# A change to a kernel

A Trainium2 kernel in Tile. Each change is traced through the code before it is run; then its result is given, and at the end why.

## The inputs

From the reference program:

~~~python
D_MODEL = 1024
BATCH = 1
SEQ = 512
DEPTH = 1
D_CONV = 1024
CONV_K = 31
D_RNN = 1280
LRU_HEADS = 16
LRU_BLOCK = D_RNN // LRU_HEADS
LRU_CONV_K = 4
LRU_C = 8.0
D_FF = ((int(math.ceil(8 * D_MODEL / 3)) + 255) // 256) * 256
IN_SPLITS = (2 * D_CONV, D_RNN, D_RNN, D_MODEL, D_MODEL)
D_IN = sum(IN_SPLITS)
EPS = 1e-6
D_FF_2 = 2816
N_MOD = 9
GLA_HEADS = 4
GLA_DK = D_MODEL // 2
GLA_DV = D_MODEL
GLA_HK = GLA_DK // GLA_HEADS
GLA_HV = GLA_DV // GLA_HEADS
GLA_RANK = 16
GLA_TAU = 16.0
GLA_CHUNK = 64
FOX_HEADS = 16
FOX_HD = D_MODEL // FOX_HEADS
FOX_W = FOX_HEADS * FOX_HD
Q_BLOCK = 128
SPLITS = (GLA_DK, GLA_DK, GLA_DV, GLA_RANK, GLA_DV, FOX_W, FOX_W, FOX_W, FOX_HEADS, D_MODEL, D_MODEL)
IN_COLS = 2 * GLA_DK + 2 * GLA_DV + GLA_RANK + 3 * FOX_W + FOX_HEADS + 2 * D_MODEL
_drawn_inputs = setup_inputs
def setup_inputs(seed=0):
    out = dict(first_inputs(seed))
    for name, value in second_inputs(seed + 1).items():
        if name != "x":
            out[name + "_2"] = value
    return out
def setup_inputs(seed=0):
    import zlib
    import numpy as np
    out = dict(_drawn_inputs(seed))
    spreads = {}
    factors = {'norm1_g': 4.742,
     'b_in': 2.683,
     'conv_dw_b': 10.443,
     'conv_ln_g': 28.54,
     'conv_ln_b': 29.64,
     'conv_b_out': 20.989,
     'lru_conv_b': 3.307,
     'lru_ba': 29.467,
     'lru_bx': 25.29,
     'norm2_g': 11.569,
     'norm_f_g': 2.668,
     'g_post_2': 3.064,
     'b_a_2': 4.912,
     'b_f_2': 52.408,
     'g_gla_2': 64.879,
     'w_pb_2': 4.3}
    for name, (base, spread) in spreads.items():
        noise = np.random.default_rng([zlib.crc32(name.encode()), seed]).standard_normal(out[name].shape)
        drawn = base * np.exp(spread * noise) if base else spread * noise
        out[name] = __import__('jax').numpy.asarray(drawn.astype(out[name].dtype))
    for name, factor in factors.items():
        out[name] = (out[name] * factor).astype(out[name].dtype)
    return out
~~~

## The kernel

This version passes the check below. Parts that the changes do not touch are left out, as marked.

~~~python
from collections import deque
from contextlib import ExitStack
import numpy as np
import concourse.bass as bass
import concourse.tile as tile
from concourse import mybir
from concourse.masks import make_identity
F32 = mybir.dt.float32
F32R = mybir.dt.float32r
BF16 = mybir.dt.bfloat16
U8 = mybir.dt.uint8
I32 = mybir.dt.int32
AF = mybir.ActivationFunctionType
ALU = mybir.AluOpType
AX = mybir.AxisListType
P = 128
T = 512
D = 1024
KT = D // P
NFF = 2816 // P
NRNN = 1280 // P
EPS = 1e-6
FULL = (0, T)
HALVES = ((0, T // 2), (T // 2, T))
_COLS = [
# ... lines 26 to 30 left out
COL = {}
# ... lines 32 to 35 left out
NCOL = _n
def lru_rows(m, k):
    return {m: (0, 0, 0), m - 1: (1, 0, 64), m + 1: (1, 64, 0)}[k]
def build(tc, I, O, dbg=None):
    nc = tc.nc
    ctx = ExitStack()
    PS = bass.MemoryType.PSUM
    cp = ctx.enter_context(tc.tile_pool(name="cp", bufs=1))
    wp = ctx.enter_context(tc.tile_pool(name="wp", bufs=1))
    sp = ctx.enter_context(tc.tile_pool(name="sp", bufs=1))
    ap = ctx.enter_context(tc.tile_pool(name="ap", bufs=1))
    pp = ctx.enter_context(tc.tile_pool(name="pp", bufs=1, space=PS))
    NA = 67
    NST, NHI, NLO = 5, 5, 5
    LA_D, LA_P = 4, 3
    NKEEP = {"w_mix_out": 3, "w_out": 3, "ffn_w2": 2}
    uid = [0]
    def nm(s):
        uid[0] += 1
        return f"{s}_{uid[0]}"
    def at(dt=F32, n="a"):
        return ap.tile([P, T], dt, tag="a", bufs=NA, name=nm(n))
    def small(w=4, n="s", dt=F32):
        return sp.tile([P, 8], dt, tag="s", bufs=24, name=nm(n))[:, :w]
    def pmm():
        return pp.tile([P, T], F32, tag="mm", bufs=3, name=nm("mm"))
    def pax():
        return pp.tile([P, T], F32, tag="ax", bufs=5, name=nm("ax"))
    act = nc.scalar.activation
    V = nc.vector
    G = nc.gpsimd
    mm = nc.tensor.matmul
    pcol = cp.tile([P, NCOL], F32, name="pcol")
    nc.gpsimd.dma_start(pcol, I["pcol"])
    def col(name, j=0, w=1):
        c = COL[name] + j
        return pcol[:, c:c + w]
    ident = cp.tile([P, P], F32, name="ident")
    make_identity(nc, ident)
    ones = cp.tile([P, P], F32, name="ones")
    G.memset(ones, 1.0)
    steps = []
    def add(units, fn, own=0.0, frac=1.0):
        us = sum(u[2] * u[3] / P * (0.647 * frac - 0.143) for u in units if u[0] == "w")
        steps.append((units, fn, us - own))
    def wunits(name, m, ktiles, cut):
        out, k = [], 0
        for c in cut:
            out.append(("w", I[name][m][:, k:k + c, :], c, P, (name, m, k)))
            k += c
        assert k == ktiles
        return out
    def split(src, hi, lo, eng=None):
        act(hi, src, AF.Copy)
        (eng or V).tensor_tensor(lo, src, hi, ALU.subtract)
    def mm3(out, whi, wlo, xh, xl, start, stop):
        mm(out, whi, xh, start=start, stop=False)
        mm(out, whi, xl, start=False, stop=False)
        mm(out, wlo, xh, start=False, stop=stop)
    def gemm(out, W, rhs, r=FULL, k0=0, K=None, M=P):
        K = len(rhs) if K is None else K
        k = k0
        for hi, lo, kc in W:
            for c in range(kc):
                h, l = rhs[k]
                mm3(out, hi[c][:, :M], lo[c][:, :M], h[:, r[0]:r[1]], l[:, r[0]:r[1]], k == 0, k == K - 1)
                k += 1
    bg = deque()
    credit = [0.0]
    NEXT = object()
    def later(us, fn):
        bg.append((us, fn))
    def runbg(us):
        credit[0] = min(credit[0] + us, 8.0)
        while bg and (bg[0] is NEXT or credit[0] >= 0.5 * bg[0][0]):
            it = bg.popleft()
            if it is NEXT:
                break
            credit[0] -= it[0]
            it[1]()
        if not bg:
            credit[0] = min(credit[0], 0.0)
    def flush(W=None):
        while bg:
            it = bg.popleft()
            if it is not NEXT:
                it[1]()
        credit[0] = 0.0
    deferred, now = [], [0]
    def defer(n, fn):
        deferred.append((now[0] + n, fn))
    def run_deferred(limit=None):
        due = [d for d in deferred if limit is None or d[0] <= limit]
        deferred[:] = [d for d in deferred if not (limit is None or d[0] <= limit)]
        for _, fn in due:
            fn()
    ones1 = ones[:, 0:1]
    def rstat(pc, accs, r):
        nt = (r[1] - r[0]) // P
        for i, acc in enumerate(accs):
            for j in range(nt):
                mm(pc[:, i * nt + j:i * nt + j + 1], acc[:, r[0] + P * j:r[0] + P * (j + 1)], ones1,
                   start=True, stop=True)
    def rsqrt(a, nt):
        y, t = small(nt), small(nt)
        V.tensor_scalar(t.bitcast(I32), a.bitcast(I32), 1, None, ALU.arith_shift_right)
        V.tensor_scalar(y.bitcast(I32), t.bitcast(I32), -1, 0x5F3759DF, ALU.mult, ALU.add)
        for _ in range(3):
            V.tensor_tensor(t, y, y, ALU.mult)
            V.scalar_tensor_tensor(t, t, -0.5, a, ALU.mult, ALU.mult)
            V.scalar_tensor_tensor(y, t, 1.5, y, ALU.add, ALU.mult)
        return y
    def bcast(y, nt):
        return bcast2(diag(y, nt), nt)
    def diag(y, nt):
        dg = at(n="dg").rearrange("p (n t) -> p n t", t=P)[:, :nt]
        V.tensor_tensor(dg, ident.unsqueeze(1).to_broadcast([P, nt, P]),
                        y.unsqueeze(2).to_broadcast([P, nt, P]), ALU.mult)
        return dg
    def bcast2(dg, nt):
        R = pax()
        mm(R[:, :nt * P], ones, dg.rearrange("p n t -> p (n t)"), start=True, stop=True)
        return R[:, :nt * P]
    def rms_diag(acc, r, scale=1.0 / D):
        nt = (r[1] - r[0]) // P
        pc = pax()
        rstat(pc, [acc], r)
        a = small(nt)
        V.tensor_scalar(a, pc[:, :nt], scale, EPS, ALU.mult, ALU.add)
        return diag(rsqrt(a, nt), nt)
    def rms_rows(acc, r, scale=1.0 / D):
        return bcast2(rms_diag(acc, r, scale), (r[1] - r[0]) // P)
    def sumsq(acc, src, r, first, scale=1.0, eng=None):
        eng = eng or V
        if first:
            act(acc[:, r[0]:r[1]], src, AF.Square, scale=scale)
        else:
            t = at(n="sq")
            act(t[:, r[0]:r[1]], src, AF.Square, scale=scale)
            eng.tensor_tensor(acc[:, r[0]:r[1]], acc[:, r[0]:r[1]], t[:, r[0]:r[1]], ALU.add)
    def pairs(n):
        return [(at(F32R, "hi"), at(F32R, "lo")) for _ in range(n)]
    def rs(t, r):
        return t[:, r[0]:r[1]]
    dcol = {}
    def derive(name, w, fn):
        t = cp.tile([P, w], F32, name="d_" + name)
        fn(t)
        dcol[name] = t
        return t
    def half(src, w):
        return lambda t: V.tensor_scalar(t, col(src, 0, w), 0.5, None, ALU.mult)
    derive("hb_in", 52, half("b_in", 52))
    derive("hdw", 8 * 31, half("conv_dw_w", 8 * 31))
    derive("hba", 10, half("lru_ba", 10))
    derive("hbx", 10, half("lru_bx", 10))
    def mk_decay(t):
        lam = col("lru_lambda", 0, 10)
        e, w, w2, s = (cp.tile([P, 10], F32, name=nm("lam")) for _ in range(4))
        act(e, lam, AF.Abs)
        act(e, e, AF.Exp, scale=-1.0)
        V.tensor_scalar(w, e, 2.0, None, ALU.add)
        V.reciprocal(w, w)
        V.tensor_tensor(w, w, e, ALU.mult)
        V.tensor_tensor(w2, w, w, ALU.mult)
        V.tensor_scalar(s, w2, 1.0 / 17, 1.0 / 15, ALU.mult, ALU.add)
        for n in (13, 11, 9, 7, 5, 3, 1):
            V.tensor_tensor(s, s, w2, ALU.mult)
            V.tensor_scalar(s, s, 1.0 / n, None, ALU.add)
        V.tensor_tensor(s, s, w, ALU.mult)
        V.tensor_scalar(e, lam, -1.0, 0.0, ALU.mult, ALU.max)
        V.scalar_tensor_tensor(s, s, 2.0, e, ALU.mult, ALU.add)
        V.tensor_scalar(t, s, -4.0, None, ALU.mult)
    derive("ndec", 10, mk_decay)
    ndec = dcol["ndec"]
    pdec = derive("pdec", 10, lambda t: V.tensor_scalar(t, ndec, -1.0, None, ALU.mult))
    mods = cp.tile([P, 72], F32, name="mods")
    crow = cp.tile([P, D], F32, name="crow")
    gp = cp.tile([P, 24], F32, name="gp")
    gq = cp.tile([P, 24], F32, name="gq")
    gfp = cp.tile([P, 8], F32, name="gfp")
    ada = {"n": 0}
    def ada_step():
        n = ada["n"]
        if n >= 72:
            return
        ada["n"] += 1
        def fn(W):
            w = W[0][:, 0]
            if n == 0:
                ada["c"] = crow
                nc.gpsimd.dma_start(crow, I["c_2"].partition_broadcast(P))
                act(crow, crow, AF.Silu)
            V.scalar_tensor_tensor(w, w, 1.0, crow, ALU.mult, ALU.mult, accum_out=mods[:, n:n + 1])
        add([("raw", I["w_ada"][n], 1, D)], fn, own=1.2)
    X = [at(n=f"x{m}") for m in range(KT)]
    for m in range(KT):
        nc.sync.dma_start(X[m], I["x"][m])
    H = {}
    def start_norm(W):
        acc = at(n="acc")
        for m in range(KT):
            sumsq(acc, X[m], FULL, m == 0)
        R = rms_rows(acc, FULL)
        H["h"] = pairs(KT)
        for m in range(KT):
            t = at(n="ht")
            V.scalar_tensor_tensor(t, X[m], col("norm1_g", m), R, ALU.mult, ALU.mult)
            split(t, *H["h"][m])
    add([], start_norm)
    def delay(acc, u, d, w, b, first=False):
        if d == 0:
            V.tensor_scalar(acc, u, w, b, ALU.mult, ALU.add)
        elif first:
            V.memset(acc[:, 0:d], 0.0)
            V.tensor_scalar(acc[:, d:], u[:, :T - d], w, None, ALU.mult)
        else:
            V.scalar_tensor_tensor(acc[:, d:], u[:, :T - d], w, acc[:, d:], ALU.mult, ALU.add)
    CV = [None] * KT
    def glu_step(m):
        st = {}
        def fa(W):
            pa = pmm()
            gemm(pa, W, H["h"])
            st["a"] = at(n="ga")
            act(st["a"], pa, AF.Identity, bias=col("b_in", m))
        def fg(W):
            pg = pmm()
            gemm(pg, W, H["h"])
            u = at(n="th")
            act(u, pg, AF.Tanh, bias=dcol["hb_in"][:, 8 + m:9 + m], scale=0.5)
            V.scalar_tensor_tensor(u, u, 1.0, st["a"], ALU.add, ALU.mult)
            cv = {}
            def taps(d0, d1):
                def f():
                    if d0 == 0:
                        cv["p"] = [pax(), pax()]
                    for d in range(d0, d1):
                        w = dcol["hdw"][:, m * 31 + 30 - d:m * 31 + 31 - d]
                        acc = cv["p"][d % 2]
                        delay(acc, u, d, w, col("conv_dw_b", m), first=d < 2)
                return f
            def total():
                CV[m] = at(n="cv")
                act(CV[m], cv["p"][0], AF.Copy)
                V.tensor_tensor(CV[m], CV[m], cv["p"][1], ALU.add)
            for d in range(0, 31, 4):
                later(2.6, taps(d, min(31, d + 4)))
            later(0.6, total)
            later(0.0, lambda: conv_sum(m))
        add(wunits("w_in", m, KT, [8]), fa)
        add(wunits("w_in", 8 + m, KT, [8]), fg, own=0.6)
    def conv_sum(m):
        if m == 1:
            H["cs"] = at(n="lnm")
            G.tensor_tensor(H["cs"], CV[0], CV[1], ALU.add)
        elif m > 1:
            G.tensor_tensor(H["cs"], H["cs"], CV[m], ALU.add)
    XB = [None] * NRNN
    XBP = [None] * NRNN
    XBN = [None] * NRNN
    def rx_step(j):
        def fn(W):
            pz = pmm()
            gemm(pz, W, H["h"])
            z, xb = at(n="rx"), at(n="xb")
            act(z, pz, AF.Identity, bias=col("b_in", 16 + j))
            for d in range(4):
                delay(xb, z, d, col("lru_conv_w", j * 4 + 3 - d), col("lru_conv_b", j))
            XB[j] = xb
            def parts():
                XBP[j] = (at(F32R, "xbh"), at(F32R, "xbl"))
                split(xb, *XBP[j])
            def sides(m):
                XBN[m] = (at(F32R, "xnh"), at(F32R, "xnl"))
                for q in range(2):
                    for k in (m - 1, m + 1):
                        if m // 5 == k // 5:
                            _, to, fr = lru_rows(m % 5, k % 5)
                            act(XBN[m][q][to:to + 64], XBP[k][q][fr:fr + 64], AF.Copy)
            defer(2, parts)
            for m in (j - 1, j) if j % 5 == 4 else (j - 1,) if j % 5 else ():
                defer(3, lambda m=m: sides(m))
        add(wunits("w_in", 16 + j, KT, [8]), fn, own=2.7)
    GT = {}
    def gate_step(g, m):
        j = g * 5 + m
        side = slice(64 if m == 0 else 0, 64 if m == 4 else P)
        def fn(W):
            (hi, lo, kc), = W
            for q, nmq in ((0, "hba"), (1, "hbx")):
                pg = pmm()
                mm3(pg, hi[2 * q], lo[2 * q], *XBP[j], True, False)
                xh, xl = (t[side] for t in XBN[j])
                mm3(pg, hi[2 * q + 1][side], lo[2 * q + 1][side], xh, xl, False, True)
                th = at(n="gt")
                act(th, pg, AF.Tanh, bias=dcol[nmq][:, j:j + 1], scale=0.5)
                GT[q, j] = th
            r, ith = GT[0, j], GT[1, j]
            tt = at(n="tt")
            act(tt, r, AF.Tanh, bias=pdec[:, j:j + 1], scale=pdec[:, j:j + 1])
            act(r, r, AF.Exp, bias=ndec[:, j:j + 1], scale=ndec[:, j:j + 1])
            a2 = at(n="a2")
            act(a2, r, AF.Square)
            V.scalar_tensor_tensor(tt, a2, 1.0, tt, ALU.add, ALU.mult)
            V.scalar_tensor_tensor(XB[j], ith, 1.0, XB[j], ALU.add, ALU.mult)
            GT[2, j] = tt
        add([("w", I["lru_w"][j], 4, P)], fn, own=1.2)
    def scan_step(g):
        def fn(W):
            for m in range(5):
                j = g * 5 + m
                act(GT[2, j], GT[2, j], AF.Sqrt, scale=0.25)
            for m in range(5):
                j = g * 5 + m
                V.tensor_tensor(XB[j], XB[j], GT[2, j], ALU.mult)
                V.tensor_tensor_scan(XB[j], GT[0, j], XB[j], 0.0, ALU.mult, ALU.add)
        add([], fn, own=6.0)
    HB = [None] * NRNN
    def rg_step(j):
        def fn(W):
            pz = pmm()
            gemm(pz, W, H["h"])
            ge = at(n="ge")
            act(ge, pz, AF.Gelu_apprx_tanh, bias=col("b_in", 26 + j))
            V.tensor_tensor(ge, ge, XB[j], ALU.mult)
            HB[j] = (at(F32R, "hbh"), at(F32R, "hbl"))
            split(ge, *HB[j])
        add(wunits("w_in", 26 + j, KT, [8]), fn, own=1.2)
    pool_steps = [len(steps) + 4, 0]
    for it in "g0 r0 r1 r2 g1 r3 r4 g2 a0 r5 a1 g3 a2 r6 a3 r7 a4 r8 r9 s0 g4 b0 g5 b1 g6 b2 g7 b3 q0 b4 q1 q2 s1 q3 q4 q5 q6 q7 q8 q9".split():
        n = int(it[1])
        {"g": glu_step, "r": rx_step, "q": rg_step, "s": scan_step, "a": lambda m: gate_step(0, m),
         "b": lambda m: gate_step(1, m)}[it[0]](n)
    YB = [None] * KT
    def yb_step(m):
        st = {}
        def fz(W):
            pz = pmm()
            gemm(pz, W, H["h"])
            th = at(n="thb")
            act(th, pz, AF.Tanh, bias=dcol["hb_in"][:, 44 + m:45 + m], scale=0.5)
            st["th"] = th
        def fy(W):
            py = pmm()
            gemm(py, W, HB)
            V.scalar_tensor_tensor(st["th"], st["th"], 1.0, py, ALU.add, ALU.mult)
            YB[m] = st["th"]
        add(wunits("w_in", 44 + m, KT, [8]), fz)
        add(wunits("lru_w_out", m, NRNN, [5, 5]), fy, own=0.6)
        if m >= 8:
            ada_step()
    U2 = []
    def ln_mean():
        pc = pax()
        rstat(pc, [H["cs"]], FULL)
        y = small(4)
        V.tensor_scalar(y, pc[:, :4], 1.0 / D, None, ALU.mult)
        H["mean"] = bcast(y, 4)
        H["lnv"] = at(n="lnv")
    def ln_var(m):
        V.tensor_tensor(CV[m], CV[m], H["mean"], ALU.subtract)
        sumsq(H["lnv"], CV[m], FULL, m == 0)
    def ln_rstd():
        H["lnr"] = rms_rows(H["lnv"], FULL)
    def ln_out(m):
        V.tensor_tensor(CV[m], CV[m], H["lnr"], ALU.mult)
        act(CV[m], CV[m], AF.Silu, bias=col("conv_ln_b", m), scale=col("conv_ln_g", m))
        U2.append((at(F32R, "u2h"), at(F32R, "u2l")))
        split(CV[m], *U2[m])
    def ln_push(W):
        later(0.9, ln_mean)
        for m in range(KT):
            later(1.2, lambda m=m: ln_var(m))
        later(3.0, ln_rstd)
        for m in range(KT):
            later(1.2, lambda m=m: ln_out(m))
    for m in range(KT):
        yb_step(m)
        if m == 0:
            add([], ln_push)
    M1, TA = [], [None] * KT
    def ga_step(m):
        def fn(W):
            pz = pmm()
            gemm(pz, W, H["h"])
            TA[m] = at(n="tha")
            act(TA[m], pz, AF.Tanh, bias=dcol["hb_in"][:, 36 + m:37 + m], scale=0.5)
        add(wunits("w_in", 36 + m, KT, [8]), fn)
    def ya_step(m):
        def fn(W):
            py = pmm()
            gemm(py, W, U2)
            y = at(n="ya")
            act(y, py, AF.Identity, bias=col("conv_b_out", m))
            V.scalar_tensor_tensor(y, TA[m], 1.0, y, ALU.add, ALU.mult)
            V.tensor_tensor(y, y, YB[m], ALU.add)
            hi, lo = at(F32R, "m1h"), at(F32R, "m1l")
            act(hi, y, AF.Copy, scale=0.5)
            V.scalar_tensor_tensor(lo, y, 0.5, hi, ALU.mult, ALU.subtract)
            M1.append((hi, lo))
        add(wunits("conv_w_out", m, KT, [8]), fn, own=1.8)
        ada_step()
    pool_steps[1] = len(steps)
    for m in range(KT):
        ga_step(m)
    ln_steps = pool_steps[1] - 20, len(steps)
    add([], flush)
    for m in range(KT):
        ya_step(m)
    def frac(r):
        return (r[1] - r[0]) / T
    def product(name, src, cuts, done, ms, r, own, back=False, between=None):
        st = {}
        K = sum(cuts)
        todo = []
        k0 = 0
        for c in cuts:
            todo += [(m, k0, c) for m in ms]
            k0 += c
        if back:
            todo.reverse()
        count = {m: 0 for m in ms}
        for m, k0, c in todo:
            count[m] += 1
            n = count[m]
            def fn(W, m=m, k0=k0, c=c, n=n):
                if n == 1:
                    st[m] = pmm()
                (hi, lo, _), = W
                for k in range(c):
                    h, l = src[k0 + k]
                    mm3(rs(st[m], r), hi[k], lo[k], rs(h, r), rs(l, r), n == 1 and k == 0,
                        n == len(cuts) and k == c - 1)
                if n == len(cuts):
                    done(rs(st[m], r), m, r)
            add([("w", I[name][m][:, k0:k0 + c, :], c, P, (name, m, k0))], fn, frac=frac(r),
                own=own if n == len(cuts) else 0.0)
            if between:
                between()
    def boundary(name, src, cuts, done, nfull, epi, first_half=None, between=None):
        for m in range(nfull):
            product(name, src, cuts, done, [m], FULL, 0.6, between=between)
        last = list(range(nfull, KT))
        product(name, src, cuts, done, last, HALVES[0], 0.34)
        add([], lambda W: bg.extend(epi(HALVES[0])))
        product(name, src, cuts, done, last, HALVES[1], 0.34, back=True)
        add([], flush)
        add([], lambda W: bg.extend(epi(HALVES[1])))
        if first_half:
            first_half(HALVES[0])
        add([], flush)
    def acc_sumsq(key, src, m, r, scale=1.0):
        if key not in H:
            H[key] = at(n="acc")
            H[key, "seen"] = set()
        seen = H[key, "seen"]
        first = all(t not in seen for t in range(r[0], r[1], T // 2))
        seen.update(range(r[0], r[1], T // 2))
        sumsq(H[key], src, r, first, scale=scale)
    def mix_done(ps, m, r):
        V.tensor_tensor(rs(X[m], r), rs(X[m], r), ps, ALU.add)
        acc_sumsq("acc", rs(X[m], r), m, r)
    def normed(r, R, pre):
        def grp(m0):
            def f():
                ts = []
                for m in range(m0, m0 + 4):
                    t = at(n="ht")
                    pre(m, rs(t, r), R[0])
                    ts.append(t)
                for m in range(m0, m0 + 4):
                    post_split(m, rs(ts[m - m0], r), r)
            return f
        return [(3.3, grp(0)), (3.3, grp(4))]
    SH = [None]
    def post_split(m, t, r):
        h, l = H["h"][m]
        h, l = rs(h, r), rs(l, r)
        if SH[0] is None:
            split(t, h, l)
        else:
            sh = SH[0](m)
            act(h, t, AF.Identity, bias=sh)
            V.scalar_tensor_tensor(l, t, sh, h, ALU.add, ALU.subtract)
    def n2_half(r):
        R = [None]
        def f0():
            if r[0] == 0:
                H["h"] = M1
            R[0] = rms_rows(H["acc"], r)
        def pre(m, t, R):
            V.scalar_tensor_tensor(t, rs(X[m], r), col("norm2_g", m), R, ALU.mult, ALU.mult)
        def end():
            if r[1] == T:
                del H["acc"]
                SH[0] = lambda m: mods[:, m:m + 1]
        return [(1.3, f0)] + normed(r, R, pre) + [(0.0, end)]
    CUT22 = [8, 7, 7]
    NH = 6
    NF = 4
    def ffn_pair(u, PF, j, r, back=False, between=None):
        st = {}
        def fin():
            s = rs(st["s"], r)
            V.tensor_tensor(s, s, rs(st["u"], r), ALU.mult)
            if j >= len(PF):
                PF.append((at(F32R, "pfh"), at(F32R, "pfl")))
            h, l = PF[j]
            split(s, rs(h, r), rs(l, r))
        def fg(W):
            pg = pmm()
            gemm(rs(pg, r), W, H["h"], r)
            st["s"] = at(n="fs")
            act(rs(st["s"], r), rs(pg, r), AF.Silu)
            if back:
                fin()
        def fu(W):
            st["u"] = pmm()
            gemm(rs(st["u"], r), W, H["h"], r)
            if not back:
                fin()
        ug, uu = u(j)
        two = [(ug, fg), (uu, fu)]
        for i, (w, f) in enumerate(two[::-1] if back else two):
            add([w], f, frac=frac(r), own=1.2 * frac(r) if i else 0.0)
            if between:
                between()
    def ffn_first(u, PF):
        def f(r):
            for j in range(NH):
                ffn_pair(u, PF, j, r) if r[0] == 0 else ffn_pair(u, PF, NH - 1 - j, r, True)
        return f
    def ffn_rest(u, PF, between=None):
        ffn_first(u, PF)(HALVES[1])
        for j in range(NH, NFF):
            ffn_pair(u, PF, j, FULL, between=between)
# ... lines 573 to 577 left out
    def ada_between():
        H["ada"] = H.get("ada", 0.0) + 1.75
        while H["ada"] >= 1.0:
            H["ada"] -= 1.0
            ada_step()
    ffn_rest(u1, PF1, ada_between)
    def mods_done(W):
        V.tensor_tensor(mods, mods, col("b_ada_2", 0, 72), ALU.add)
        for i in range(3):
            c = slice(8 * i, 8 * i + 8)
            V.scalar_tensor_tensor(gp[:, c], mods[:, 24 * i + 8:24 * i + 16], 1.0, col("g_pre_2", 8 * i, 8),
                                   ALU.add, ALU.mult)
            V.scalar_tensor_tensor(gq[:, c], mods[:, 24 * i + 16:24 * i + 24], 0.5 if i != 1 else 1.0,
                                   col("g_post_2", 8 * i, 8), ALU.mult, ALU.mult)
        V.tensor_tensor(gfp, gp[:, 0:8], col("norm_f_g", 0, 8), ALU.mult)
    def ffn1_done(ps, m, r):
        V.tensor_tensor(rs(X[m], r), rs(X[m], r), ps, ALU.add)
        acc_sumsq("acc", rs(X[m], r), m, r)
        acc_sumsq("acc2", rs(X[m], r), m, r, scale=col("norm_f_g", m))
    def nf_half(r):
        R, R1 = [None], [None]
        def f0():
# ... lines 600 to 605 left out
            V.tensor_scalar(a, pc[:, :nt], 1.0 / D, EPS, ALU.mult, ALU.add)
            r1 = rsqrt(a, nt)
            V.scalar_tensor_tensor(b, pc[:, nt:2 * nt], 1.0 / D, r1, ALU.mult, ALU.mult)
            V.tensor_tensor(b, b, r1, ALU.mult)
            V.tensor_scalar(b, b, EPS, None, ALU.add)
            r2 = rsqrt(b, nt)
            V.tensor_tensor(r2, r2, r1, ALU.mult)
            R[0] = bcast(r2, nt)
            R1[0] = bcast(r1, nt)
        def pre(m, t, R):
            V.scalar_tensor_tensor(t, rs(X[m], r), gfp[:, m:m + 1], R, ALU.mult, ALU.mult)
        def xs():
            for m in range(KT):
                V.scalar_tensor_tensor(rs(X[m], r), rs(X[m], r), col("norm_f_g", m), R1[0], ALU.mult, ALU.mult)
            if r[1] == T:
                del H["acc"], H["acc2"]
        return [(2.5, f0)] + normed(r, R, pre) + [(3.2, xs)]
    def ada_rest():
        ada_step()
        if ada["n"] == 72 and "end" not in ada:
            ada["end"] = True
            add([], mods_done)
    boundary("ffn_w2", PF1, CUT22, ffn1_done, NF, nf_half, ffn_first(u2, PF2), ada_rest)
    assert "end" in ada
    def y_done(i, ps, m, r):
        if "Y" not in H:
            H["Y"] = [None] * KT
        if H["Y"][m] is None:
            H["Y"][m] = at(n="y")
        act(rs(H["Y"][m], r), ps, AF.Copy, scale=gq[:, 8 * i + m:8 * i + m + 1])
        acc_sumsq("accy", ps, m, r)
    def post_half(i, src, last=False):
        def epi(r):
            Y = H["Y"]
            Ry, R = [None], [None]
            nt = (r[1] - r[0]) // P
            def f0():
                Ry[0] = rms_diag(H["accy"], r)
            def upd(m0):
                def f():
                    for m in range(m0, m0 + 2):
                        y, x = rs(Y[m], r), rs(X[m], r)
                        V.tensor_tensor(y, y, Ry[0], ALU.mult)
                        V.tensor_tensor(x, x, y, ALU.add)
                        if last:
                            nc.sync.dma_start(O["out"][m][:, r[0]:r[1]], x)
                        else:
                            acc_sumsq("accx", x, m, r)
                return f
            def f2():
                if r[0] == 0:
                    H["h"] = src[:KT]
                    SH[0] = lambda m: mods[:, 24 * (i + 1) + m:24 * (i + 1) + m + 1]
                R[0] = rms_diag(H["accx"], r)
            def f1():
                Ry[0] = bcast2(Ry[0], nt)
            def f3():
                R[0] = bcast2(R[0], nt)
            def pre(m, t, R):
                V.scalar_tensor_tensor(t, rs(X[m], r), gp[:, 8 * (i + 1) + m:8 * (i + 1) + m + 1], R,
                                       ALU.mult, ALU.mult)
            def end():
                if r[1] == T:
                    del H["accy"], H["Y"]
                    H.pop("accx", None)
# ... lines 671 to 676 left out
    HK, HV, HD = 128, 256, 64
    reset = cp.tile([P, T], U8, name="reset")
# ... lines 679 to 681 left out
    LEVELS = [64, 32, 16, 8, 4, 2, 1]
    lmask = cp.tile([P, 7, P], U8, name="lmask")
    maskb = cp.tile([P, P], BF16, name="maskb")
    identb = cp.tile([P, P], BF16, name="identb")
# ... lines 686 to 706 left out
    Q, K_, LA, S = [None] * 4, [None] * 4, [None] * 4, {}
    VA, VB, OA, RW = [[], []], [[], []], [], {}
    QH, KH, PR, PTT, OB = {}, {}, {}, {}, [None] * KT
    def small_half(r):
        def fn(W):
            ps = pmm()
            gemm(ps[0:48, r[0]:r[1]], W, H["h"], r, M=48)
            if "al" not in S:
                S["al"], S["fz"] = at(n="al"), at(n="fz")
            act(S["al"][0:16, r[0]:r[1]], ps[0:16, r[0]:r[1]], AF.Copy)
            act(S["fz"][32:48, r[0]:r[1]], ps[32:48, r[0]:r[1]], AF.Identity, bias=col("b_f_2")[32:48])
        add([("w", I["w2sm"], 8, 48, "w2sm")], fn, frac=frac(r) * 2.6)
    def fox_row(h):
        for t, F in zip(KH[h], S["F"]):
            G.dma_start(t[HD:HD + 1], F[32 + h:33 + h])
    def fox_qk(h2, isq, r=FULL, row=True):
        def fn(W):
            ps = pmm()
            gemm(rs(ps, r), W, H["h"], r)
            for e in range(2):
                h = 2 * h2 + e
                L = QH if isq else KH
                if h not in L:
                    L[h] = (at(F32R, "qh" if isq else "kh"), at(F32R, "ql" if isq else "kl"))
                    if isq:
                        G.memset(L[h][0][HD:HD + 1].bitcast(F32), 1.0)
                hi, lo = (t[0:HD, r[0]:r[1]] for t in L[h])
                pe = ps[e * HD:(e + 1) * HD, r[0]:r[1]]
                if isq:
                    act(hi, pe, AF.Copy, scale=HD ** -0.5)
                    V.scalar_tensor_tensor(lo, pe, HD ** -0.5, hi, ALU.mult, ALU.subtract)
                else:
                    split(pe, hi, lo)
                if not isq and row:
                    fox_row(h)
        add(wunits("w2fm", (16 if isq else 24) + h2, KT, [8]), fn, frac=frac(r), own=1.2 * frac(r))
    NPRE, NQA = 1, 3
    def mix_first(r):
        todo = [lambda: small_half(r)]
        for j in range(NQA):
            for isq in (True, False):
                todo.append(lambda j=j, isq=isq: qa_step(j, isq, r))
        for j in range(NPRE):
            for isq in (True, False):
                todo.append(lambda j=j, isq=isq: fox_qk(j, isq, r, False))
        for f in todo if r[0] == 0 else todo[::-1]:
            f()
    def qa_step(j, isq, r=FULL):
        def fn(W):
            ps = pmm()
            gemm(rs(ps, r), W, H["h"], r)
            L = Q if isq else K_
            if L[j] is None:
                L[j] = at(n="qk")
            act(rs(L[j], r), rs(ps, r), AF.Copy, scale=HK ** -0.5 if isq else 1.0)
        add(wunits("w2fm", j if isq else 4 + j, KT, [8]), fn, frac=frac(r))
    boundary("w_dn1", PF2, CUT22, lambda *a: y_done(0, *a), NF, post_half(0, PF2), mix_first)
    mix_first(HALVES[1])
    xd = ctx.enter_context(tc.tile_pool(name="xd", bufs=1, space=bass.MemoryType.DRAM)).tile([KT, P, T], F32, name="xd")
    def x_out(W):
        for m in range(KT):
            nc.sync.dma_start(xd[m], X[m])
            X[m] = None
    def x_in(W):
        for m in range(KT):
            X[m] = at(n="x")
            nc.sync.dma_start(X[m], xd[m])
    add([], x_out)
    def logsig(zs, sl):
        es = [at(n="ls") for _ in zs]
        for z, e in zip(zs, es):
            act(e[sl], z[sl], AF.Abs)
        for e in es:
            act(e[sl], e[sl], AF.Exp, scale=-1.0)
        for e in es:
            act(e[sl], e[sl], AF.Ln, bias=1.0)
        for z, e in zip(zs, es):
            V.scalar_tensor_tensor(z[sl], z[sl], 0.0, e[sl], ALU.min, ALU.subtract)
    def forget(W):
        fz = S.pop("fz")
        q = slice(32, 48)
        logsig([fz], q)
        F = at(n="F")
        V.tensor_tensor_scan(F[q], ones[q, 0:1].to_broadcast([16, T]), fz[q], 0.0, ALU.mult, ALU.add)
        V.tensor_scalar(F[q], F[q], -1.0, None, ALU.mult)
        S["F"] = at(F32R, "Fh"), at(F32R, "Fl")
        split(F[q], S["F"][0][q], S["F"][1][q])
        for h in range(2 * NPRE):
            fox_row(h)
# ... lines 796 to 809 left out
    VST = {}
    def v_steps(g, dst, k0=0, k1=4):
        st = VST.setdefault(g, {})
        for kp in range(k0, k1):
            def fn(W, kp=kp):
                if kp == 0:
                    st["ps"] = [pax() for _ in range(4)]
                (hi, lo, kc), = W
                for c in range(2):
                    k = 2 * kp + c
                    h, l = H["h"][k]
                    for t in range(4):
                        sl = slice(t * P, (t + 1) * P)
                        o = st["ps"][t]
                        mm(o, h[:, sl], hi[c], start=k == 0, stop=False)
                        mm(o, l[:, sl], hi[c], start=False, stop=False)
                        mm(o, h[:, sl], lo[c], start=False, stop=k == 7)
                if kp == 3:
                    for t in range(4):
                        dst.append((at(F32R, "vh"), at(F32R, "vl")))
                        split(st["ps"][t], *dst[t])
            add([("w", I["w2v"][g, kp], 2, T)], fn, own=2.4 if kp == 3 else 0.0)
    def r_step(j):
        def fn(W):
            ps = pmm()
            gemm(ps, W, H["h"])
            w = at(n="rw")
            act(w, ps, AF.Tanh, scale=0.5)
            V.scalar_tensor_tensor(w, w, 1.0, ps, ALU.add, ALU.mult)
            RW[j] = w
        add(wunits("w2fm", 8 + j, KT, [8]), fn, own=0.6)
    ITAU = 1.0 / 16.0
    def gla_level(h, l):
        def f():
# ... lines 844 to 850 left out
            E = at(n="E")
# ... lines 852 to 868 left out
    def gla_diag(h):
        def f():
            ps = pax()
            for j in range(4):
                sl = slice(j * P, (j + 1) * P)
                mm(ps[:, sl], K_[h][:, sl], Q[h][:, sl], start=True, stop=True)
            A3, p3 = (t.rearrange("p (n t) -> p n t", t=P) for t in (S["A", h], ps))
            V.copy_predicated(A3, lmask[:, 6].unsqueeze(1).to_broadcast([P, 4, P]), p3)
        return f
    def gla_off(h):
        def f():
# ... lines 880 to 900 left out
            A = S.pop(("A", h))
            hl = [(at(F32R, "Ah"), at(F32R, "Al")) for _ in range(3)]
            dst = [(0, 0), (1, 0), (2, 0), (2, 2)]
            for j, (i, o) in enumerate(dst):
                split(blk(A, j), blk(hl[i][0], o), blk(hl[i][1], o))
            for i, o, n, src in ((0, 1, 3, p0[:, 0:3 * P]), (1, 1, 2, p1[:, 0:2 * P]), (2, 1, 1, p1[:, 2 * P:3 * P])):
                split(src, blk(hl[i][0], o, n), blk(hl[i][1], o, n))
            S["AT", h] = [tuple(blk(hl[i][q], o, 4 - j) for q in (0, 1)) for j, (i, o) in enumerate(dst)]
        return f
    def gla_out(h):
        def f():
            AT = S.pop(("AT", h))
            acc = at(n="acc")
            os = []
            for i in range(2):
# ... lines 916 to 920 left out
                o = at(n="oa")
                act(o, ps, AF.Copy)
                sumsq(acc, ps, FULL, i == 0)
                os.append(o)
            R = rms_rows(acc, FULL, 1.0 / HV)
# ... lines 926 to 931 left out
    def push(fs):
        add([], lambda W: bg.extend(fs))
    def gla(h):
        return [(2.0, gla_level(h, l)) for l in range(7)] + [(0.6, gla_diag(h)), (3.2, gla_off(h)), (4.0, gla_out(h))]
# ... lines 936 to 954 left out
    def fox_trans(h):
# ... lines 956 to 958 left out
        for b, js in enumerate(((0,), (1,), (2, 3))):
            ps = pax()
            o = 0
            for j in js:
                out.append((b, o, 4 - j))
                for i in range(j, 4):
                    nc.tensor.transpose(ps[:, o * P:(o + 1) * P], src[i][:, j * P:(j + 1) * P], ident)
                    o += 1
            split(ps[:, :o * P], hl[b][0][:, :o * P], hl[b][1][:, :o * P])
        PTT[h] = [tuple(hl[b][q][:, o * P:(o + n) * P] for q in (0, 1)) for b, o, n in out]
    def fox_out(h):
        pt = PTT.pop(h)
        ps = pax()
        c = slice((h % 8) // 2 * P, (h % 8) // 2 * P + P)
        for j in range(4):
            vh, vl = VB[h // 8][j]
            mm3(ps[:, j * P:], vh[:, c], vl[:, c], *pt[j], j == 0, j == 3)
        if OB[h // 2] is None:
            OB[h // 2] = (at(F32R, "obh"), at(F32R, "obl"))
        q = slice((h % 2) * HD, (h % 2) * HD + HD)
        hi, lo = OB[h // 2]
        split(ps[q], hi[q], lo[q])
    def slot(n):
        def fn(W):
            if n < 16:
                fox_scores(n)
            if 0 <= n - 2 < 16:
                fox_out(n - 2)
            if 0 <= n - 1 < 16:
                fox_trans(n - 1)
        add([], fn, own=5.0 if n < 16 else 2.0)
    TG, T2, MG, OAP = [None] * KT, [None] * KT, [], []
    def gate(wj, m):
        def fn(W):
            ps = pmm()
            gemm(ps, W, H["h"])
            TG[m] = at(n="mg")
            act(TG[m], ps, AF.Tanh, scale=0.5)
        add(wunits("w2fm", wj, KT, [8]), fn)
    def val_b(m):
        def fn(W):
            ps = pmm()
            gemm(ps, W, OB)
            V.scalar_tensor_tensor(TG[m], TG[m], 1.0, ps, ALU.add, ALU.mult)
            T2[m] = TG[m]
        add(wunits("w_pb", m, KT, [8]), fn, own=0.6)
    def val_a(m):
        def fn(W):
            ps = pmm()
            gemm(ps, W, OAP)
            y = TG[m]
            V.scalar_tensor_tensor(y, y, 1.0, ps, ALU.add, ALU.mult)
            V.tensor_tensor(y, y, T2[m], ALU.add)
            hi, lo = at(F32R, "mh"), at(F32R, "ml")
            act(hi, y, AF.Copy, scale=0.5)
            V.scalar_tensor_tensor(lo, y, 0.5, hi, ALU.mult, ALU.subtract)
            MG.append((hi, lo))
        add(wunits("w_pa", m, KT, [8]), fn, own=1.8)
    def side_b(m):
        gate(40 + m, m)
        val_b(m)
# ... lines 1020 to 1055 left out
    def oa_split(W):
        flush()
        for o in OA:
            OAP.append((at(F32R, "oah"), at(F32R, "oal")))
            split(o, *OAP[-1])
    add([], oa_split)
    for m in range(KT):
# ... lines 1063 to 1087 left out
    def dma_to(n):
        while pos["d"] < min(n, len(flat)):
            kind, src, kc, w = flat[pos["d"]][0][:4]
            st = wp.tile([P, 8 * P], F32, tag="st", bufs=NST, name=nm("st"))
            st = st[:, :kc * w].rearrange("p (k c) -> p k c", c=w)
            nc.sync.dma_start(st, src)
            staged[pos["d"]] = st
            pos["d"] += 1
    def prep_one(step):
# ... lines 1097 to 1102 left out
        else:
            his, los = [], []
            if n in kept:
                for c in range(0, kc, T // w):
                    e = min(kc, c + T // w)
                    hi, lo = (at(F32R, t)[:, :(e - c) * w].rearrange("p (k c) -> p k c", c=w) for t in ("khi", "klo"))
                    split(st[:, c:e], hi, lo)
                    his += [hi[:, k] for k in range(e - c)]
                    los += [lo[:, k] for k in range(e - c)]
            else:
                hi = wp.tile([P, 8 * P], F32R, tag="whi", bufs=NHI, name=nm("whi"))
                lo = wp.tile([P, 8 * P], F32R, tag="wlo", bufs=NLO, name=nm("wlo"))
                hi, lo = (t[:, :kc * w].rearrange("p (k c) -> p k c", c=w) for t in (hi, lo))
                split(st, hi, lo, G if n in on_pool else None)
                his += [hi[:, k] for k in range(kc)]
                los += [lo[:, k] for k in range(kc)]
            ready[n] = (his, los, kc)
        pos["p"] += 1
    def live(step):
        return sum(1 for n, v in ready.items() if isinstance(v, tuple) and n not in kept and last[n] >= step)
# ... lines 1123 to 1144 left out
def pack(inputs):
    f = {k: np.asarray(v) for k, v in inputs.items()}
    A = {}
    def cols(v):
        v = np.asarray(v).reshape(-1, P)
        return v.T
# ... lines 1151 to 1166 left out
    def blocks(w):
        k, m = w.shape
        return np.ascontiguousarray(w.reshape(k // P, P, m // P, P).transpose(2, 1, 0, 3))
# ... lines 1170 to 1186 left out
    for g in range(2):
        for q, name in enumerate(("lru_wa", "lru_wx")):
            for h in range(8):
                blk, h0, h1 = f[name][0, g * 8 + h], h * 80, h * 80 + 80
                for m in range(h0 // P, (h1 - 1) // P + 1):
                    for k in range(h0 // P, (h1 - 1) // P + 1):
                        i, to, fr = lru_rows(m, k)
                        r0, r1 = max(h0, k * P), min(h1, (k + 1) * P)
                        c0, c1 = max(h0, m * P), min(h1, (m + 1) * P)
                        r = to - fr - k * P
                        a[g * 5 + m, r0 + r:r1 + r, 2 * q + i, c0 - m * P:c1 - m * P] = \
                            blk[r0 - h0:r1 - h0, c0 - h0:c1 - h0]
    A["lru_w"] = a
    return A
def kernel(**inputs):
# ... lines 1202 to 1205 left out
    I = {n: nc.dram_tensor(n, a.shape, mybir.dt.from_np(a.dtype), kind="ExternalInput").ap()
         for n, a in arrays.items()}
    out = nc.dram_tensor("out", (KT, P, T), F32, kind="ExternalOutput").ap()
# ... lines 1209 to 1214 left out
~~~

## The check

Each version is built for the chip and then run in the instruction-level simulator with its race detector on. The run must end, and the outputs must be finite and agree with the reference within bounds. A version can fail by a data race, a semaphore race, a deadlock, NaN or inf, wrong values, a read of memory that it has not written, or a refusal by the build. The simulator fills memory that was never written with NaN and refuses most reads of bytes that still belong to an earlier tile. Tile gives a tile its slot at its first write; tiles of one tag take their slots in the order in which the code first writes them, while other ready work may be reordered; a deadlock over slots is found when the kernel is built.

## Change 1, to the kernel above

~~~diff
--- before.py
+++ after.py
@@ -312,7 +312,7 @@
                     for k in (m - 1, m + 1):
                         if m // 5 == k // 5:
                             _, to, fr = lru_rows(m % 5, k % 5)
-                            act(XBN[m][q][to:to + 64], XBP[k][q][fr:fr + 64], AF.Copy)
+                            nc.sync.dma_start(XBN[m][q][to:to + 64], XBP[k][q][fr:fr + 64])
             defer(2, parts)
             for m in (j - 1, j) if j % 5 == 4 else (j - 1,) if j % 5 else ():
                 defer(3, lambda m=m: sides(m))
@@ -363,7 +363,7 @@
             split(ge, *HB[j])
         add(wunits("w_in", 26 + j, KT, [8]), fn, own=1.2)
     pool_steps = [len(steps) + 4, 0]
-    for it in "g0 r0 r1 r2 g1 r3 r4 g2 a0 r5 a1 g3 a2 r6 a3 r7 a4 r8 r9 s0 g4 b0 g5 b1 g6 b2 g7 b3 q0 b4 q1 q2 s1 q3 q4 q5 q6 q7 q8 q9".split():
+    for it in "g0 r0 r1 r2 r3 r4 g1 a0 r5 a1 g2 a2 r6 a3 g3 a4 r7 s0 g4 r8 r9 b0 g5 b1 g6 b2 g7 b3 b4 s1 q0 q1 q2 q3 q4 q5 q6 q7 q8 q9".split():
         n = int(it[1])
         {"g": glu_step, "r": rx_step, "q": rg_step, "s": scan_step, "a": lambda m: gate_step(0, m),
          "b": lambda m: gate_step(1, m)}[it[0]](n)
~~~

### Trace

1. Hunk 1 sits in `sides(m)` inside `rx_step`. The ScalarE `act(..., AF.Copy)` that fills 64 partitions of `XBN[m][q]` from `XBP[k][q]` becomes `nc.sync.dma_start`. Both tiles are `F32R`, tag "a" (67 slots), 512 columns. Hunk 2 reorders the step string: r3 and r4 move ahead of g1, the glu steps slide, s0 now precedes r8 and r9, and b4 and s1 now precede q0.

2. Is every name in hunk 2 still present once? The new string holds g0..g7, r0..r9, a0..a4, b0..b4, s0, s1, q0..q9: 40 items, as before. `wunits` travel with their steps, so each `W` stays paired with its function.

3. Are the producers still ahead of the gates? Counting `start_norm` as step 0 gives g0=1,2; r0=3; r1=4; r2=5; r3=6; r4=7; g1=8,9; a0=10. `defer(2, parts)` places XBP[0] at 5 and XBP[1] at 6. `sides(0)` is deferred by r1 to 7. All precede a0 at 10.

4. Middle and last trips: r5=11, a1=12, g2=13,14, a2=15, r6=16, a3=17, g3=18,19, a4=20, r7=21, s0=22, g4=23,24, r8=25, r9=26, b0=27. r4 defers `sides(3)` and `sides(4)` to 10, before a3 and a4. r6 defers `sides(5)` to 19, before b0 at 27. r7 defers `sides(6)` to 24, and b1 is at 30. r8 defers `sides(7)` to 28, and b2 is at 33. r9 defers `sides(8)` and `sides(9)` to 29, and b3 and b4 are at 36 and 37. The caller of `run_deferred` is not printed; on these counts each gate has its inputs.

5. Do the scans and `rg_step` keep their order? s0 (22) follows a4 (20), so `GT[2, 0..4]` exist; s1 (38) follows b4 (37). q0 at 39 onwards multiplies by `XB[j]` after both scans. The glu order stays 0 to 7, so `conv_sum` creates `H["cs"]` at m=1 first. This closes.

6. Does hunk 1 move the right bytes? For m=1, k=0, `lru_rows` gives (1, 0, 64): to=0, fr=64, a 64-partition copy; for k=2 it gives to=64, fr=0. For m=0 only k=1 runs, filling 64..127, and `gate_step` uses `side = slice(64, P)`. For m=4 only 0..63 is filled, and `side` is 0..63. Coverage is the same as before, and dim 0 alone steps partitions.

7. Would the change of writer lose ordering? Tile tracks each tile's accesses and generates the semaphores, so `split` into `XBP` → DMA → `mm3` in the gate is RAW-tracked. The two DMAs of one tile write disjoint halves. No race follows.

8. Is the operand legal for the queue? The source is `at(F32R, "xbh")` or `at(F32R, "xbl")`, the destination `at(F32R, "xnh")` or `at(F32R, "xnl")`, with no `bitcast` on either. The Trainium skill's page on DMA says that a cast during DMA is tied to SWDGE (GpSimd) and enforced at build time, and that a float32r source is read as float32, so a float32r destination always casts. The equal declared dtypes therefore do not save it: the transfer is float32 into float32r, a cast, issued on SP, which is HWDGE.

9. Does another printed DMA into `F32R` contradict that? `fox_row` writes `KH` tiles, also `F32R`, with `G.dma_start`, the GpSimd queue. The printed `nc.sync` transfers are `X[m]`, `st`, `xd` and `O["out"]`, all `F32`. So the printed code has no float32r destination on `nc.sync`, and step 8 stands.

10. Slots of tag "a": moving r3 and r4 forward lengthens some lifetimes (`xb`, `XBP`), while `cv` tiles of g2 and g3 appear later. The total over 67 slots depends on `prep_one` and the kept tiles, which are partly left out, so it cannot be formed. Any such deadlock would also come after the refused instruction is created, because scheduling happens on exit from the context.

11. Forecast: the reorder in hunk 2 looks sound on the dependencies. The first fault to be met, on every schedule, should be the first `nc.sync.dma_start` into `XBN[0][0]`, a casting DMA on a hardware queue, which the builder is expected to reject while the kernel is traced.

Verdict before the run: the build refuses it (chance of passing: 8 in 100).

### Result

The version was refused by the build.

~~~text
ValueError: only gpsimd can initiate dmas that cast (dtypes that differ, or float32r to float32r), but attempted to cast in_=AP(tensor=Tile(name='xbh_99_479', shape=VecI64([128, 512]), dtype=dt.float32r, base_partition=0, manual_sbuf_range=None, manual_base_name=None, donated_from=None), offset=0, ap=[[512, 64], [1, 512]], const_val=None, runtime_checks=(), dep_tracking_offset=None) to out=AP(tensor=Tile(name='xnh_107_521', shape=VecI64([128, 512]), dtype=dt.float32r, base_partition=0, manual_sbuf_range=None, manual_base_name=None, donated_from=None), offset=32768, ap=[[512, 64], [1, 512]], const_val=None, runtime_checks=(), dep_tracking_offset=None)
  line 1138, in build: run_deferred(now[0])
  line 131, in run_deferred: fn()
  line 318, in <lambda>: defer(3, lambda m=m: sides(m))
  line 315, in sides: nc.sync.dma_start(XBN[m][q][to:to + 64], XBP[k][q][fr:fr + 64])
~~~

## Trying a fix

Step 8 found this: the refused transfer is `xbh_99_479` to `xnh_107_521`, both float32r, issued on `nc.sync`; offset 32768 is 64 rows of 512. The repair tried here issues it from GpSimd, as `fox_row` does. No other printed `nc.sync` transfer has a float32r destination.

~~~diff
--- before.py
+++ after.py
@@ -313,5 +313,5 @@
                         if m // 5 == k // 5:
                             _, to, fr = lru_rows(m % 5, k % 5)
-                            nc.sync.dma_start(XBN[m][q][to:to + 64], XBP[k][q][fr:fr + 64])
+                            G.dma_start(XBN[m][q][to:to + 64], XBP[k][q][fr:fr + 64])
             defer(2, parts)
             for m in (j - 1, j) if j % 5 == 4 else (j - 1,) if j % 5 else ():
~~~

The GpSimd queue may cast, and `fox_row` already moves float32r to float32r there. The values were rounded by `split`, so the copy should leave them unchanged. No tile is added. The refusal hid the scheduling of hunk 2: tag "a" has 67 slots, and the second group of gates is tight, but by the printed lifetimes no tighter than the old order. Left-out lines keep a small risk of a slot deadlock. Chance of passing: 86 in 100.

The patched version passed the check.

The run confirms that issuing the copy with `G.dma_start` cures the fault; the patched version was not run on a chip. It gives up the sync queue for this copy. The reorder passed only together with the patch, and the try's claim that the second group of gates is no tighter for slots than in the old order was given without a count and rests partly on left-out lines, so it is not proven.

## Why change 1 failed

The rule is that a DMA into float32r is always a cast, since even a float32r source is read as float32, and a cast has to be issued from GpSimd; it comes from the Trainium skill's page on DMA, which the builder's message confirms. Before the change, the same copy was a ScalarE `act(..., AF.Copy)`, an engine instruction, so the DMA rule did not apply to it.

On a chip. The build refuses this version, so no program exists and nothing reaches a chip.

The trace in hindsight. The forecast was right. Step 8 decided it, by noting that equal declared F32R dtypes on the SP queue still count as a cast; step 9 backed it with `G.dma_start` in `fox_row` on GpSimd. Step 11 named the right first call.

Step 10 left the slots of tag "a" open, and step 4 left the caller of `run_deferred` open. The patched version keeps the order of hunk 2 and passed the check, which shows no deadlock for that order with the copy on the GpSimd queue. No second fault showed.

To carry over. When an engine copy becomes a DMA, check the dtypes that its operands declare: dtypes that differ make it a cast, a float32r destination makes it one even from a float32r source, and a DMA that casts has to be issued from GpSimd, not from the sync or scalar queue.
